# A change to a kernel

A Trainium2 kernel in raw Bass for eight cores. Each change is traced through the code before it is run; then its result is given, and at the end why.

## The inputs

From the reference program:

~~~python
D_MODEL = 2048
BATCH = 4
SEQ = 2048
DEPTH = 1
DEC_BATCH = 128
DEC_SEQ = 8
D_MIX = D_MODEL
D_A = (3 * D_MIX) // 8
D_B = (3 * D_MIX) // 8
D_X = D_MIX - D_A - D_B
H_A = 4
HD_A = D_A // H_A
CHUNK_A = 128
H_B = 4
DV_B = D_B // H_B
DK_B = DV_B // 2
D_BK = H_B * DK_B
GATE_RANK = 16
GATE_TAU = 16.0
CHUNK_B = 64
H_X = 4
HD_X = D_X // H_X
N_MEM = 256
EPS = 1e-6
IN_WIDTHS = (D_A, D_A, D_A, D_BK, D_BK, D_B, GATE_RANK, D_B, D_X, D_X)
D_IN = sum(IN_WIDTHS)
def setup_inputs(seed: int = 0) -> dict:
    key = jax.random.key(seed)
    ks = jax.random.split(key, 20)
    f32 = jnp.float32
    nrm = lambda k, s: jax.random.normal(k, s, f32)
    return {
        "x_prompt": nrm(ks[0], (BATCH, SEQ, D_MODEL)),
        "x_sample": nrm(ks[1], (DEC_BATCH, DEC_SEQ, D_MODEL)),
        "mem_prompt": nrm(ks[2], (BATCH, N_MEM, D_MODEL)),
        "state_gla": nrm(ks[3], (DEPTH, DEC_BATCH, H_B, DK_B, DV_B)),
        "cache_mem_k": nrm(ks[4], (DEPTH, DEC_BATCH, N_MEM, H_X, HD_X)),
        "cache_mem_v": nrm(ks[5], (DEPTH, DEC_BATCH, N_MEM, H_X, HD_X)),
        "norm_w": 1.0 + 0.02 * nrm(ks[6], (DEPTH, D_MODEL)),
        "w_in": nrm(ks[7], (DEPTH, D_MODEL, D_IN)) * D_MODEL ** -0.5,
        "a_vnorm_w": 1.0 + 0.02 * nrm(ks[8], (DEPTH, D_A)),
        "a_ws": nrm(ks[9], (DEPTH, H_A, CHUNK_A, CHUNK_A)) * CHUNK_A ** -0.5,
        "a_bs": 0.02 * nrm(ks[10], (DEPTH, H_A, CHUNK_A)),
        "b_wa": nrm(ks[11], (DEPTH, GATE_RANK, D_BK)) * GATE_RANK ** -0.5,
        "b_ba": 0.02 * nrm(ks[12], (DEPTH, D_BK)),
        "b_onorm_w": 1.0 + 0.02 * nrm(ks[13], (DEPTH, DV_B)),
        "mem_norm_w": 1.0 + 0.02 * nrm(ks[14], (DEPTH, D_MODEL)),
        "w_mem_kv": nrm(ks[15], (DEPTH, D_MODEL, 2 * D_X)) * D_MODEL ** -0.5,
        "w_out": nrm(ks[16], (DEPTH, D_MIX, D_MODEL)) * D_MIX ** -0.5,
        "final_norm_w": 1.0 + 0.02 * nrm(ks[17], (D_MODEL,)),
    }
~~~

## The kernel

This version passes the check below. Parts that the changes do not touch are left out, as marked.

~~~python
import numpy as np
from contextlib import ExitStack
import concourse.bass as bass
import concourse.mybir as mybir
from concourse.bass_utils import run_bass_kernel_spmd
F32 = mybir.dt.float32
BF16 = mybir.dt.bfloat16
AF = mybir.ActivationFunctionType
ALU = mybir.AluOpType
AX = mybir.AxisListType
D = 2048
DIN = 5648
EPS = 1e-6
NT = 1152
C_AU, C_AV, C_AG = 0, 768, 1536
# ... lines 16 to 27 stand in the diff
         "bg0": ("in", C_BG, 384, 2, ("kv_mm", "k", 2)), "bg1": ("in", C_BG + 384, 384, 3, ("kv_mm", "v", 0, 1)),
         "x2": ("in", C_XQ + 768, 256, 0, ("kv_mm", "v", 1, 1)), "ag1": ("in", C_AG + 384, 384, 1, ("g_mm", "xg", 1, 2)),
# ... lines 30 to 42 left out
class Book:
# ... lines 44 to 47 left out
    def up(self, name, *key, by=1):
        self.count[name] = self.count.get(name, 0) + by
        assert (name,) + key not in self.noted, (name,) + key
        self.noted[(name,) + key] = self.count[name]
        return by
    def at(self, name, *key):
        return 1 if self.known is None else self.known.noted[(name,) + key]
    def last(self, name):
        return 16 if self.known is None else self.known.count[name]
# ... lines 57 to 62 left out
def program(book):
    nc = bass.Bass("TRN2", target_bir_lowering=False)
    up, at, last = book.up, book.at, book.last
    dr = {}
    def din(name, shape):
        dr[name] = nc.dram_tensor(name, list(shape), F32, kind="ExternalInput").ap()
    def dout(name, shape):
# ... lines 70 to 84 stand in the diff
        place = {"at": base}
        def sb(name, shape, dt):
            n = int(np.prod(shape[1:])) * (4 if dt == F32 else 2)
            t = nc.alloc_sbuf_tensor_at(name, list(shape), dt, offset=place["at"])
            place["at"] += (n + 31) // 32 * 32
            assert place["at"] <= nc.sbuf_usable_end, name
            return t
        def area(start):
            place["at"] = start
        P = [es.enter_context(nc.psum_tensor(f"P{i}", [128, 512], F32)) for i in range(6)]
        T = [es.enter_context(nc.psum_tensor(f"T{i}", [128, 1024], BF16)) for i in range(2)]
# ... lines 96 to 98 left out
        ident = sb("ident", [128, 128], BF16)
# ... lines 100 to 102 left out
        normw = sb("normw_c", [128, 16], F32)
        memw = sb("memw_c", [128, 16], F32)
# ... lines 105 to 108 left out
        rw = sb("rw", [128, 16, 16], BF16)
# ... lines 110 to 115 left out
        nss = sb("nss", [128, 20], F32); nms = sb("nms", [128, 20], F32); nrs = sb("nrs", [128, 20], F32)
        oss = sb("oss", [128, 9, 4], F32); oms = sb("oms", [128, 9, 4], F32); ors = sb("ors", [128, 9, 4], F32)
# ... lines 118 to 127 stand in the diff
        branchT = sb("branchT", [128, 16, NT], BF16)
        W0 = place["at"]
        W = [sb(f"W{i}", [128, 16, 384], BF16) for i in range(4)]
        K0 = place["at"]
        area(BR0)
        preT = sb("preT", [128, 16, 1024], BF16)
        ex_p = [sb(f"ex_p{i}", [128, 512], F32) for i in range(2)]
# ... lines 135 to 154 stand in the diff
        ex = {n: [sb(f"{n}{i}", [128, 384], F32) for i in range(2)] for n in ("exg", "ce")}
        area(K0)
        kin = sb("kin", [128, 6, NT], BF16)
        kout = sb("kout", [128, 3, NT], BF16)
# ... lines 159 to 227 left out
        area(H0)
        ysl = [sb(f"ysl{i}", [128, D], F32) for i in range(2)]
        wf_b = sb("wf_b", [128, D], F32)
        scale = 128.0 ** -0.5
# ... lines 232 to 237 stand in the diff
            held = {}
            ring = {"banks": [0, 1, 2, 3, 4, 5], "next": 0}
            def free(b):
                if b in held:
                    name, *key = held.pop(b)
                    pe.wait_ge(S[name], at(name, *key))
            def banks(*bs):
                ring["banks"], ring["next"] = list(bs), 0
            def take(what):
                b = ring["banks"][ring["next"] % len(ring["banks"])]
                ring["next"] += 1
                free(b)
                bank_of[what] = b
                return b
# ... lines 252 to 262 left out
            def tok(b, act_T, t0, w, c0, n, name, *key):
# ... lines 264 to 270 stand in the diff
            def rows_tr(i):
                pe.wait_ge(S["xsb"], at("xsb", i))
                for half in range(2):
                    free(f"T{half}")
                    for k in range(8):
                        src = x_tok[:, i, :] if i < 8 else xsb[i % 2][:] if i < 17 else mxsb[i - 17][:]
                        kk = half * 8 + k
                        ins = pe.transpose(out=T[half][:, k * 128:(k + 1) * 128], in_=src[:, kk * 128:(kk + 1) * 128], identity=ident[:])
                    ins.then_inc(S["xtr"], up("xtr", i, half))
# ... lines 280 to 296 stand in the diff
                for c in range(3):
                    bz = take(("z", g, b, c))
                    pe.matmul(P[bz][:, 0:n], lhsT=bwa[0:17, c * 128:(c + 1) * 128], rhs=rT[0:17, t0:t0 + n], start=True,
                              stop=True).then_inc(S["z_mm"], up("z_mm", g, b, c))
                    held[bz] = ("sp", g, b, c)
            def keys(g, b, c, w):
                t0, n = (PB if g == "p" else TB)[b]
                bk = take(("k", g, b, c))
                feat(bk, 128, preT if g == "p" else hT, t0, n, w, c * 128, "k_mm", g, b, c)
                held[bk] = ("kout", g, b, c)
            def gate(name, c, b):
# ... lines 308 to 312 left out
                held[bg] = ("gu", c, b) if name == "au" else ("sg", name, c, b)
            def fill(items):
                for name, c, b in items:
                    gate(name, c, b)
# ... lines 317 to 366 stand in the diff
            for c, b in main_blocks():
                t0, n = TB[b]
                bq = take(("q", b, c))
# ... lines 370 to 372 left out
            pe.wait_ge(S["Ma"], at("Ma", 14))
            pe.wait_ge(S["Md"], at("Md", 15))
            sA, sB = take("SA"), take("SB")
            for h in range(4):
                for c, r0, rn in PIECES[h]:
                    dst = P[sB][r0:r0 + rn, 0:192] if c == 2 else P[sA][r0:r0 + rn, c * 192:(c + 1) * 192]
# ... lines 379 to 428 left out
            def out_tr(ci):
                free("T0")
                pe.wait_ge(S["ob"], at("ob", ci, 3))
                src = obs if ci == 8 else ob
# ... lines 433 to 447 left out
            for s in range(16):
# ... lines 449 to 458 left out
                for h in range(4):
                    for c, r0, rn in PIECES[h]:
                        dst = P[uB][r0:r0 + rn, 0:192] if c == 2 else P[uA][r0:r0 + rn, c * 192:(c + 1) * 192]
# ... lines 462 to 615 left out
                        mix(8)
# ... lines 617 to 644 stand in the diff
                    if i >= 2:
                        act.wait_ge(S["G"], at("G", *zs[i - 2]))
# ... lines 647 to 660 stand in the diff
            def silu(name, c, b):
                t0, n = TB[b]
                act.wait_ge(S["g_mm"], at("g_mm", name, c, b))
                act.activation(out=branchT[:, GATE_K[name] + c, t0:t0 + n], in_=P[bank_of[name, c, b]][:, 0:n], func=AF.Silu
# ... lines 665 to 668 left out
                        silu(name, c, b)
# ... lines 670 to 695 stand in the diff
            for j, (c, b) in enumerate(main_blocks()):
                t0, n = TB[b]
# ... lines 698 to 704 stand in the diff
            for j, (c, b) in enumerate(main_blocks()):
                t0, n = TB[b]
# ... lines 707 to 709 left out
                else:
                    act.wait_ge(S["kout"], at("kout", "m", *main_blocks()[7 + j][::-1]))
                act.activation(out=ex["exg"][i][:], in_=G[:, c, t0:t0 + n], func=AF.Exp, scale=1.0 / 16).then_inc(S["exq"], up("exq", b, c))
            act.wait_ge(S["exq"], at("exq", 2, 2))
            for half in range(2):
                for j, t in enumerate((8, 0, 1, 2, 3, 4, 5, 6, 7)):
                    act.wait_ge(S["v_mm"], at("v_mm", half, t))
                    act.copy(out=vb[:, t, half * 384:(half + 1) * 384], in_=P[bank_of["v", half, t]][:, 0:384]).then_inc(S["vb"], up("vb", half, t))
                    if half == 1 and j in (4, 6):
                        square(17 + (j - 4) // 2)
            for c in range(4):
                for b in range(3):
                    t0, n = TB[b]
                    act.wait_ge(S["xq_mm"], at("xq_mm", c, b))
                    if c == 0 and b == 0:
                        act.wait_ge(S["xsb"], at("xsb", 18))
                    act.copy(out=qxT[:, c, t0:t0 + n], in_=P[bank_of["xq", c, b]][:, 0:n]).then_inc(S["qx"], up("qx", c, b))
# ... lines 727 to 737 left out
            def o_squares(ci):
                act.wait_ge(S["so_mm" if ci == 8 else "o_mm"], at("so_mm", 15) if ci == 8 else at("o_mm", ci))
                dst = obs if ci == 8 else ob
# ... lines 741 to 816 left out
            for q in (1, 3):
                act.activation(out=ysl[0][:, q * 512:(q + 1) * 512], in_=ysl[0][:, q * 512:(q + 1) * 512], func=AF.Copy,
                               scale=yrs[:, 8:9]).then_inc(S["yss"], up("yss", 9, q))
        def dve_program(dve):
            def features(i):
                if i < 8:
                    dst, t0, w = preT, i * 128, normw
                elif i < 17:
                    dst, t0, w = hT, (i - 8) * 128, normw
                else:
                    dst, t0, w = hmT, (i - 17) * 128, memw
                for half in range(2):
                    dve.wait_ge(S["xtr"], at("xtr", i, half))
# ... lines 830 to 903 stand in the diff
                t0, n = TB[b]
                j = 3 * b + c
                pk = P[bank_of["k", "m", b, c]]
                dve.wait_ge(S["k_mm"], at("k_mm", "m", b, c))
                dve.wait_ge(S["exk"], at("exk", b, c))
                for p in (2 * c, 2 * c + 1):
                    dve.scalar_tensor_tensor(out=kin[:, p, t0:t0 + n], in0=pk[:, 0:n], scalar=pm[:, p:p + 1], in1=ex["exg"][j % 2][:],
                                             op0=ALU.mult, op1=ALU.mult).then_inc(S["kin"], up("kin", b, p))
                dve.wait_ge(S["exe"], at("exe", b, c))
                dve.tensor_tensor(out=kout[:, c, t0:t0 + n], in0=pk[:, 0:n], in1=ex["ce"][j % 2][:], op=ALU.mult).then_inc(S["kout"], up("kout", "m", b, c))
            for c, b in main_blocks():
# ... lines 915 to 918 left out
                dve.scalar_tensor_tensor(out=qin[:, c, t0:t0 + n], in0=P[bank_of["q", b, c]][:, 0:n], scalar=96.0 ** -0.5, in1=ex["exg"][i][:],
                                         op0=ALU.mult, op1=ALU.mult).then_inc(S["qin"], up("qin", b, c))
            dve.wait_ge(S["S_mm"], at("S_mm"))
            dve.tensor_copy(out=Sst[:, 0:2, :].rearrange("p c e -> p (c e)"), in_=P[bank_of["SA"]][:, 0:384]).then_inc(S["Sst"], up("Sst", -1, 0))
            dve.tensor_copy(out=Sst[:, 2, :], in_=P[bank_of["SB"]][:, 0:192]).then_inc(S["Sst"], up("Sst", -1))
# ... lines 924 to 932 left out
            def masked(ci):
                dst, msk = (sTs, maskS) if ci == 8 else (sTb[ci % 2], maskT)
# ... lines 935 to 937 left out
            def o_scale(ci):
                dst = obs if ci == 8 else ob
# ... lines 940 to 943 left out
            def o_gate(ci):
                dve.wait_ge(S["o_tr"], at("o_tr", ci))
                dst = branchT[:, 6:12, ci * 128:(ci + 1) * 128]
# ... lines 947 to 958 left out
            for s in range(16):
# ... lines 960 to 962 left out
                for c in range(3):
                    src = P[bank_of["uB", s]][:, 0:192] if c == 2 else P[bank_of["uA", s]][:, c * 192:(c + 1) * 192]
# ... lines 965 to 968 left out
            def state(ci):
                dve.wait_ge(S["st_mm"], at("st_mm", ci))
                dve.wait_ge(S["Sb"], at("Sb", ci))
                for c in range(3):
                    src = P[bank_of["cB", ci]][:, 0:192] if c == 2 else P[bank_of["cA", ci]][:, c * 192:(c + 1) * 192]
# ... lines 974 to 1037 left out
            def xp_gate(g, h):
                dve.wait_ge(S["xp_pv"], at("xp_pv", g, h))
                dst = branchT[:, 12 + h, g * 512:(g + 1) * 512]
# ... lines 1041 to 1056 left out
            def mixed(t):
                bias = biasS if t == 8 else biasT
                for half in range(2):
                    dve.wait_ge(S["mx_mm"], at("mx_mm", t, half))
                    src = P[bank_of["mx", t, half]][:, 0:384].rearrange("p (c i) -> p c i", c=3)
                    dst = branchT[:, half * 3:half * 3 + 3, t * 128:(t + 1) * 128]
# ... lines 1063 to 1065 left out
            for t in range(9):
                dve.wait_ge(S["vrs"], at("vrs", t))
                for half in range(2):
                    src, w = P[bank_of["av", t, half]][:, 0:384], wv_b[:, half * 384:(half + 1) * 384]
# ... lines 1070 to 1104 left out
            for q in (0, 2):
                dve.wait_ge(S["yn"], at("yn", "w", q))
                dve.tensor_scalar(out=ysl[0][:, q * 512:(q + 1) * 512], in0=ysl[0][:, q * 512:(q + 1) * 512], scalar1=yrs[:, 8:9], scalar2=None,
                                  op0=ALU.mult).then_inc(S["yn"], up("yn", 8, q))
        def pool_program(pool):
            def load(name):
                src, c0, n, slot, before = SLABS[name]
                if before is not None:
                    pool.wait_ge(S[before[0]], at(*before))
                pool.dma_start(out=W[slot][:, :, 0:n], in_=wview[src][:, :, c0:c0 + n]).then_inc(S[f"w{slot}"], up(f"w{slot}", name, by=16))
            def rows(i):
# ... lines 1116 to 1119 left out
                pool.tensor_tensor(out=nrs[:, i:i + 1], in0=nms[:, i:i + 1], in1=mhalf[:, 0:1], op=ALU.pow).then_inc(S["nrs"], up("nrs", i))
                pool.wait_ge(S["nrs"], at("nrs", i))
# ... lines 1122 to 1137 stand in the diff
            pool.memset(resets[:], 1.0).then_inc(S["cst"], up("cst", "resets"))
            pool.wait_ge(S["cst"], at("cst", "resets"))
# ... lines 1140 to 1146 left out
            pool.tensor_copy(out=ident[:], in_=ident_f[:]).then_inc(S["cst"], up("cst", "ident"))
# ... lines 1148 to 1159 left out
                               channel_multiplier=-1).then_inc(S["cst"], up("cst", "blockmask"))
# ... lines 1161 to 1166 stand in the diff
            for name in ("q", "v0", "v1"):
                load(name)
            for c, b in main_blocks():
                t0, n = TB[b]
                j = 3 * b + c
                pool.wait_ge(S["G"], at("G", "m", b, c))
# ... lines 1173 to 1179 stand in the diff
                ins = pool.tensor_tensor(out=dst[:, 0:np_].rearrange("p (m i) -> p m i", m=m),
                                         in0=G[:, c, t0 + 127:t0 + np_:128].unsqueeze(2).broadcast_to([128, m, 128]),
                                         in1=G[:, c, t0:t0 + np_].rearrange("p (m i) -> p m i", m=m), op=ALU.subtract)
# ... lines 1183 to 1306 left out
            for t in range(9):
                pool.wait_ge(S["vss"], at("vss", t, 1))
                pool.tensor_tensor(out=vsum[:, t:t + 1], in0=vss[:, t, 0:1], in1=vss[:, t, 1:2], op=ALU.add).then_inc(S["vsum"], up("vsum", t))
# ... lines 1310 to 1314 left out
            for t in range(9):
                if t < 8:
                    pool.wait_ge(S["yss"], at("yss", t))
                else:
                    pool.wait_ge(S["yss"], at("yss", 8, 2))
                    pool.tensor_tensor(out=yss[:, 8:9], in0=yss[:, 8:9], in1=yss[:, 9:10], op=ALU.add).then_inc(S["yms"], up("yms", 8, 0))
                    pool.wait_ge(S["yms"], at("yms", 8, 0))
                    pool.tensor_tensor(out=yss[:, 8:9], in0=yss[:, 8:9], in1=yss[:, 10:11], op=ALU.add).then_inc(S["yms"], up("yms", 8, 1))
                    pool.wait_ge(S["yms"], at("yms", 8, 1))
                    pool.wait_ge(S["yss"], at("yss", 8, 3))
                    pool.tensor_tensor(out=yss[:, 8:9], in0=yss[:, 8:9], in1=yss[:, 11:12], op=ALU.add).then_inc(S["yms"], up("yms", 8, 2))
                    pool.wait_ge(S["yms"], at("yms", 8, 2))
                pool.tensor_scalar(out=yms[:, t:t + 1], in0=yss[:, t:t + 1], scalar1=1.0 / D, scalar2=EPS, op0=ALU.mult, op1=ALU.add
                                   ).then_inc(S["yms"], up("yms", t))
                pool.wait_ge(S["yms"], at("yms", t))
                pool.tensor_tensor(out=yrs[:, t:t + 1], in0=yms[:, t:t + 1], in1=mhalf[:, 0:1], op=ALU.pow).then_inc(S["yrs"], up("yrs", t))
# ... lines 1331 to 1351 stand in the diff
            sp.wait_ge(S["qin"], at("qin", 2, 2))
            sp.dma_start(out=mxf1[:], in_=dr["mem"][128:256, :]).then_inc(S["mx1"], up("mx1", by=16))
            def load_state(s):
                if s >= 5:
                    sp.wait_ge(S[f"so{s % 5}"], at(f"so{s % 5}", s - 5))
                sp.dma_start(out=S0f[s % 5][:], in_=dr["s0"][s].rearrange("(c p) e -> p c e", c=3)).then_inc(S[f"s0{s % 5}"], up(f"s0{s % 5}", s, by=16))
# ... lines 1358 to 1360 left out
            for j in range(8):
                sp.wait_ge(S["kst"], at("kst", j))
                dst = dr["mkT"][j * 128:(j + 1) * 128, :] if j < 4 else dr["mv"][(j % 2) * 128:(j % 2 + 1) * 128, ((j - 4) // 2) * 256:((j - 4) // 2 + 1) * 256]
                sp.dma_start(out=dst, in_=kst[j][:]).then_inc(S["kvo"], up("kvo", j, by=16))
            for s in range(16):
# ... lines 1366 to 1368 left out
                sp.dma_start(out=dr["ss"][s].rearrange("(c p) e -> p c e", c=3), in_=S0f[s % 5][:]).then_inc(S[f"so{s % 5}"], up(f"so{s % 5}", s, by=16))
            sp.wait_ge(S["Sst"], at("Sst", 7, 2))
            sp.dma_start(out=dr["sp"].rearrange("(c p) e -> p c e", c=3), in_=Sst[:]).then_inc(S["spo"], up("spo", by=16))
# ... lines 1372 to 1376 left out
            for t in range(2):
                src = dr["xp"][t * 128:(t + 1) * 128, :]
# ... lines 1379 to 1383 left out
            for t in range(9):
                if t + 2 < 9:
                    sp.wait_ge(S["yss"], at("yss", t))
                    src = dr["xp"][(t + 2) * 128:(t + 3) * 128, :] if t + 2 < 8 else dr["xs"]
# ... lines 1388 to 1408 left out
def kernel(x_prompt, x_sample, mem_prompt, state_gla, cache_mem_k, cache_mem_v,
# ... lines 1410 to 1419 left out
    wsT = np.ascontiguousarray(a_s.transpose(2, 0, 1))
    wsTs = np.zeros((128, 4, 128), np.float32)
    for s in range(16):
        wsTs[8 * s:8 * s + 8, :, 8 * s:8 * s + 8] = wsT[0:8, :, 0:8]
# ... lines 1424 to 1430 stand in the diff
        "w_mem_kv": f(w_mem_kv).reshape(D, 1024), "w_out": f(w_out).reshape(D, D), "final_norm_w": f(final_norm_w).reshape(1, D),
    }
    zeros_pre = np.zeros((1024, D), np.float32)
# ... lines 1434 to 1469 left out
~~~

## The check

Each version is built for the chip and then run in the instruction-level simulator with its race detector on. The run must end, and the outputs must be finite and agree with the reference within bounds. A version can fail by a data race, a semaphore race, a deadlock, NaN or inf, wrong values, a read of memory that it has not written, or a refusal by the build. The simulator fills memory that was never written with NaN and refuses most reads of bytes that still belong to an earlier tile.

## Change 1, to the kernel above

~~~diff
--- before.py
+++ after.py
@@ -16,12 +16,14 @@
 C_BQ, C_BK, C_BV, C_BR, C_BG = 2304, 2688, 3072, 3840, 3856
 C_XQ = 4624
 TB = [(0, 384), (384, 384), (768, 384)]
-PB = [(0, 512), (512, 512)]
+PB = [(0, 512), (512, 256), (768, 256)]
+PRE_ROWS = (4, 5, 6, 7, 2, 3, 0, 1)
+KP_GROUPS = [((0, 1), (2,)), ((0, 1, 2),), ((0, 1, 2),)]
 PIECES = [[(0, 0, 96)], [(0, 96, 32), (1, 0, 64)], [(1, 64, 64), (2, 96, 32)], [(2, 0, 96)]]
 HEAD = [[(0, 0)], [(1, 0), (2, 1)], [(3, 1), (4, 2)], [(5, 2)]]
 PIECE_ROWS = [(0, 96), (96, 32), (0, 64), (64, 64), (96, 32), (0, 96)]
 KPERM = np.concatenate([np.arange(256), np.arange(288, 384), np.arange(256, 288)])
-SLABS = {"k": ("in", C_BK, 384, 0, None), "q": ("in", C_BQ, 384, 1, ("M_mm", 15)), "v0": ("in", C_BV, 384, 2, ("M_mm", 15)),
+SLABS = {"k": ("k", 0, 384, 0, None), "q": ("in", C_BQ, 384, 1, ("M_mm", 15)), "v0": ("in", C_BV, 384, 2, ("M_mm", 15)),
          "v1": ("in", C_BV + 384, 384, 3, ("M_mm", 15)), "x0": ("in", C_XQ, 384, 0, ("k_mm", "m", 2, 2)),
          "x1": ("in", C_XQ + 384, 384, 1, ("q_mm", 2, 2)), "kv0": ("kv", 0, 384, 2, ("v_mm", 0, 7)),
          "kv1": ("kv", 384, 384, 3, ("v_mm", 1, 7)), "kv2": ("kv", 768, 256, 0, ("xq_mm", 2, 2)),
@@ -70,15 +72,15 @@
         dr[name] = nc.dram_tensor(name, list(shape), F32, kind="ExternalOutput").ap()
     din("xp", [1024, D]); din("xpre", [1024, D]); din("xs", [128, D]); din("mem", [256, D])
     din("s0", [16, 384, 192]); din("ckT", [16, 512, 256]); din("cv", [16, 256, 512])
-    din("normw", [128, 16]); din("memw", [128, 16]); din("w_in", [D, DIN]); din("a_vnorm_w", [1, 768])
+    din("normw", [128, 16]); din("memw", [128, 16]); din("w_in", [D, DIN]); din("w_k", [128, 16, 384]); din("w_r", [128, 16, 16]); din("a_vnorm_w", [1, 768])
     din("wsT", [128, 4, 128]); din("wsTs", [128, 4, 128]); din("biasT", [128, 6, 128]); din("biasS", [128, 6, 128])
     din("bwa", [17, 384]); din("b_onorm_w", [1, 192])
     din("w_mem_kv", [D, 1024]); din("w_out", [D, D]); din("final_norm_w", [1, D])
     dout("yp", [1024, D]); dout("ys", [128, D]); dout("mkT", [512, 256]); dout("mv", [256, 512])
     dout("sp", [384, 192]); dout("ss", [16, 384, 192]); dout("cvs", [128, 768])
-    wview = {"in": dr["w_in"].rearrange("(k p) c -> p k c", p=128), "kv": dr["w_mem_kv"].rearrange("(k p) c -> p k c", p=128)}
+    wview = {"in": dr["w_in"].rearrange("(k p) c -> p k c", p=128), "kv": dr["w_mem_kv"].rearrange("(k p) c -> p k c", p=128), "k": dr["w_k"]}
     wout_v = dr["w_out"].rearrange("(k p) c -> p k c", p=128)
-    TILES = [(dr["xpre"], t) for t in range(8)] + [(dr["xp"], t) for t in range(8)] + [(dr["xs"], 0)]
+    TILES = [(dr["xpre"], t) for t in PRE_ROWS] + [(dr["xp"], t) for t in range(8)] + [(dr["xs"], 0)]
     with ExitStack() as es:
         S = Sems(nc, es)
         base = (nc.sbuf_base + 31) // 32 * 32
@@ -118,10 +120,11 @@
         vss = sb("vss", [128, 9, 2], F32); vsum = sb("vsum", [128, 16], F32); vms = sb("vms", [128, 16], F32); vrs = sb("vrs", [128, 16], F32)
         yss = sb("yss", [128, 12], F32); yms = sb("yms", [128, 16], F32); yrs = sb("yrs", [128, 16], F32)
         amx = sb("amx", [128, 12, 4], F32); anb = sb("anb", [128, 12, 4], F32); asm = sb("asm", [128, 12, 4], F32); ars = sb("ars", [128, 12, 4], F32)
-        gend = sb("gend", [128, 4], F32)
+        gend = sb("gend", [128, 9], F32)
         dec = sb("dec", [128, 3, 24], F32)
         H0 = place["at"]
         ident_f = sb("ident_f", [128, 128], F32)
+        xf_pre = [sb(f"xf{i}", [128, D], F32) for i in range(3, 7)]
         area(H0)
         hT = sb("hT", [128, 16, NT], BF16)
         BR0 = place["at"]
@@ -135,20 +138,20 @@
         area(BR0)
         M = sb("M", [128, 16, 384], BF16)
         hmT = sb("hmT", [128, 16, 256], BF16)
-        kob_p = sb("kob_p", [128, 8, 384], BF16)
         area(W0 + 12288)
         x_tok = sb("x_tok", [128, 8, D], BF16)
         ws_f = sb("ws_f", [128, 4, 128], F32)
         wss_f = sb("wss_f", [128, 4, 128], F32)
         area(K0)
-        xf = [sb(f"xf{i}", [128, D], F32) for i in range(3)]
+        xf = [sb(f"xf{i}", [128, D], F32) for i in range(3)] + xf_pre
         xsb = [sb(f"xsb{i}", [128, D], BF16) for i in range(2)]
         rT = sb("rT", [17, NT], F32)
         gte = [sb(f"gte{i}", [128, 512], F32) for i in range(2)]
         gtl = [sb(f"gtl{i}", [128, 512], F32) for i in range(2)]
         G0 = place["at"]
         G_p = sb("G_p", [128, 3, 1024], F32)
-        kout_p = sb("kout_p", [128, 3, 1024], BF16)
+        kout_p = sb("kout_p", [128, 3, 512], BF16)
+        kob_p = sb("kob_p", [128, 8, 384], BF16)
         junk = sb("junk", [128, D], BF16)
         area(G0)
         G = sb("G", [128, 3, NT], F32)
@@ -232,6 +235,8 @@
         bank_of = {}
         def main_blocks():
             return [(c, b) for b in range(3) for c in range(3)]
+        def xbuf(i):
+            return i if i < 7 else (i - 7) % 3
         def tile_of(n):
             return n * 128
         def pe_program(pe):
@@ -264,7 +269,8 @@
                 for k in range(16):
                     ins = pe.matmul(P[b][:, 0:n], lhsT=act_T[:, k, t0:t0 + 128], rhs=w[:, k, c0:c0 + n], start=(k == 0), stop=(k == 15))
                 ins.then_inc(S[name], up(name, *key))
-            def warm(b, n):
+            def warm(n):
+                b = ring["banks"][ring["next"] % len(ring["banks"])]
                 free(b)
                 for i in range(n):
                     pe.matmul(P[b][:, 0:512], lhsT=ident[:], rhs=ones_b[:], start=True, stop=True)
@@ -280,17 +286,13 @@
                     held[f"T{half}"] = ("hT", i, half)
             def decay(g, b):
                 t0, n = (PB if g == "p" else TB)[b]
-                hi = 4 * b + 3 if g == "p" else (8 + 3 * b + 2)
+                hi = (3, 5, 7)[b] if g == "p" else (8 + 3 * b + 2)
                 pe.wait_ge(S["hT"], at("hT", hi, 1))
                 br = take(("r", g, b))
                 for k in range(16):
                     ins = pe.matmul(P[br][0:16, 0:n], lhsT=rw[:, k, :], rhs=(preT if g == "p" else hT)[:, k, t0:t0 + n], start=(k == 0), stop=(k == 15))
                 ins.then_inc(S["r_mm"], up("r_mm", g, b))
                 held[br] = ("rT", g, b)
-                if g == "p":
-                    warm((br + 1) % 3, 4)
-                else:
-                    warm((br + 1) % 6, 4 if b == 0 else 8)
             def z(g, b):
                 t0, n = (PB if g == "p" else TB)[b]
                 pe.wait_ge(S["rT"], at("rT", g, b))
@@ -317,50 +319,78 @@
             pe.wait_ge(S["cst"], at("cst", "ident"))
             pe.wait_ge(S["cst"], at("cst", "ones_b"))
             for i in range(4):
-                warm(5, 24 if i == 1 else 8)
+                warm(12)
                 rows_tr(i)
-            warm(5, 6)
+            warm(6)
             pe.wait_ge(S["w_r"], at("w_r"))
             pe.wait_ge(S["cdma"], last("cdma"))
-            banks(0, 1, 2)
+            def kp_tr(b):
+                pe.wait_ge(S["kout"], at("kout", "p", b, 2))
+                t0, n = PB[b]
+                k0 = 256 if b == 2 else 0
+                for j, cs in enumerate(KP_GROUPS[b]):
+                    tb = (j + b) % 2
+                    free(f"T{tb}")
+                    for t in range(n // 128):
+                        for i, c in enumerate(cs):
+                            at0 = (t * len(cs) + i) * 128
+                            ins = pe.transpose(out=T[tb][:, at0:at0 + 128], in_=kout_p[:, c, k0 + t * 128:k0 + (t + 1) * 128], identity=ident[:])
+                    ins.then_inc(S["kp_tr"], up("kp_tr", b, j))
+                    held[f"T{tb}"] = ("kob_p", b, j)
             decay("p", 0)
+            warm(4)
             z("p", 0)
+            warm(8)
             wk = slab("k")
-            banks(3, 4, 5)
-            for c in range(3):
-                keys("p", 0, c, wk)
-                rows_tr(4 + c)
-            rows_tr(7)
-            banks(0, 1, 2)
-            warm(0, 8)
+            keys("p", 0, 0, wk)
+            rows_tr(4)
+            keys("p", 0, 1, wk)
+            rows_tr(5)
+            keys("p", 0, 2, wk)
             decay("p", 1)
+            rows_tr(6)
             z("p", 1)
+            kp_tr(0)
             for c in range(3):
                 keys("p", 1, c, wk)
-            warm(0, 14)
+            rows_tr(7)
+            warm(6)
+            decay("p", 2)
+            warm(4)
+            kp_tr(1)
+            z("p", 2)
+            for c in range(3):
+                keys("p", 2, c, wk)
             rows_tr(8)
-            banks(3, 4, 5, 0, 1, 2)
-            for c in range(3):
-                warm(0, 8)
-                rows_tr(9 + c)
-                free(f"T{c % 2}")
-                pe.wait_ge(S["kout"], at("kout", "p", 1, c))
-                for t in range(8):
-                    ins = pe.transpose(out=T[c % 2][:, t * 128:(t + 1) * 128], in_=kout_p[:, c, t * 128:(t + 1) * 128], identity=ident[:])
-                ins.then_inc(S["kp_tr"], up("kp_tr", c))
-                held[f"T{c % 2}"] = ("kob_p", c)
-            pe.wait_ge(S["kob_p"], at("kob_p", 2))
-            for k in range(16):
-                b = take(("M", k))
-                for t in range(8):
+            def m_part(k, t0, t1):
+                if t0 == 0:
+                    take(("M", k))
+                b = bank_of["M", k]
+                for t in range(t0, t1):
                     ins = pe.matmul(P[b][:, 0:384], lhsT=x_tok[:, t, k * 128:(k + 1) * 128], rhs=kob_p[:, t, :], start=(t == 0), stop=(t == 7))
-                ins.then_inc(S["M_mm"], up("M_mm", k))
-                held[b] = ("Ma" if k % 2 == 0 else "Md", k)
-                if k % 3 == 2:
-                    rows_tr(12 + k // 3)
-            for b in range(3):
-                decay("m", b)
-                z("m", b)
+                if t1 == 8:
+                    ins.then_inc(S["M_mm"], up("M_mm", k))
+                    held[b] = ("Ma" if k % 2 == 0 else "Md", k)
+            pe.wait_ge(S["kob_p"], at("kob_p", 1, 0))
+            for k in range(3):
+                m_part(k, 0, 6)
+            kp_tr(2)
+            rows_tr(9)
+            pe.wait_ge(S["kob_p"], at("kob_p", 2, 0))
+            for k in range(3):
+                m_part(k, 6, 8)
+            for k in range(2, 16):
+                if k > 2:
+                    m_part(k, 0, 8)
+                if k % 2 == 0:
+                    rows_tr(9 + k // 2)
+                if k in (6, 12):
+                    decay("m", k // 6 - 1)
+                if k in (8, 14):
+                    z("m", (k - 2) // 6 - 1)
+            decay("m", 2)
+            warm(8)
+            z("m", 2)
             for c, b in main_blocks():
                 keys("m", b, c, wk)
             w = slab("q")
@@ -617,28 +647,38 @@
         def act_program(act):
             def square(i):
                 if i < 17:
-                    act.wait_ge(S[f"x{i % 3}"], at(f"x{i % 3}", i))
+                    act.wait_ge(S[f"x{xbuf(i)}"], at(f"x{xbuf(i)}", i))
                     if i:
                         act.wait_ge(S["ss"], at("ss", i - 1))
-                    out, src = junk[:], xf[i % 3]
+                    out, src = junk[:], xf[xbuf(i)]
                 else:
                     act.wait_ge(S[f"mx{i - 17}"], at(f"mx{i - 17}"))
                     out, src = mxsb[i - 17][:], (mxf0, mxf1)[i - 17]
                     act.wait_ge(S["exq"], at("exq", 2, 2))
                 act.activation(out=out, in_=src[:], func=AF.Square, accum_out=nss[:, i:i + 1]).then_inc(S["ss"], up("ss", i))
-            zs = [("p", b, c) for b in range(2) for c in range(3)] + [("m", b, c) for b in range(3) for c in range(3)]
+            zs = [("p", b, c) for b in range(3) for c in range(3)] + [("m", b, c) for b in range(3) for c in range(3)]
             def r_copy(g, b):
                 t0, n = (PB if g == "p" else TB)[b]
                 act.wait_ge(S["r_mm"], at("r_mm", g, b))
                 if g == "p" and b == 0:
                     act.wait_ge(S["cst"], at("cst", "rT"))
                 if g == "m":
-                    act.wait_ge(S["z_mm"], at("z_mm", "p", 1, 2))
+                    act.wait_ge(S["z_mm"], at("z_mm", "p", 2, 2))
                 act.copy(out=rT[0:16, t0:t0 + n], in_=P[bank_of["r", g, b]][0:16, 0:n]).then_inc(S["rT"], up("rT", g, b))
             def softplus(g, b):
                 n = (PB if g == "p" else TB)[b][1]
+                def magnitude(c):
+                    i = zs.index((g, b, c))
+                    act.wait_ge(S["z_mm"], at("z_mm", g, b, c))
+                    if i >= 2:
+                        act.wait_ge(S["gtl"], at("gtl", *zs[i - 2]))
+                    act.activation(out=gte[i % 2][:, 0:n], in_=P[bank_of["z", g, b, c]][:, 0:n], func=AF.Abs).then_inc(S["zc"], up("zc", g, b, c))
+                magnitude(0)
+                magnitude(1)
                 for c in range(3):
                     i = zs.index((g, b, c))
+                    if c == 2:
+                        magnitude(2)
                     act.wait_ge(S["zc"], at("zc", g, b, c))
                     act.activation(out=gte[i % 2][:, 0:n], in_=gte[i % 2][:, 0:n], func=AF.Exp, scale=-1.0).then_inc(S["gte"], up("gte", g, b, c))
                     act.wait_ge(S["gte"], at("gte", g, b, c))
@@ -647,14 +687,20 @@
                     act.activation(out=gtl[i % 2][:, 0:n], in_=gte[i % 2][:, 0:n], func=AF.Ln, bias=1.0).then_inc(S["gtl"], up("gtl", g, b, c))
             def prefix_decay(b, c):
                 j = 3 * b + c
-                act.wait_ge(S["gend"], at("gend"))
+                t0, n = PB[b]
+                act.wait_ge(S["gend"], at("gend", b))
                 if j >= 2:
                     act.wait_ge(S["kout"], at("kout", "p", *divmod(j - 2, 3)))
-                act.activation(out=ex_p[j % 2][:], in_=G_p[:, c, b * 512:(b + 1) * 512], func=AF.Exp, scale=-1.0 / 16,
-                               bias=gend[:, c:c + 1]).then_inc(S["ex_p"], up("ex_p", b, c))
-            def kob_prefix(c):
-                act.wait_ge(S["kp_tr"], at("kp_tr", c))
-                act.copy(out=kob_p[:, :, c * 128:(c + 1) * 128], in_=T[c % 2][:].rearrange("p (t d) -> p t d", t=8)).then_inc(S["kob_p"], up("kob_p", c))
+                act.activation(out=ex_p[j % 2][:, 0:n], in_=G_p[:, c, t0:t0 + n], func=AF.Exp, scale=-1.0 / 16,
+                               bias=gend[:, 3 * b + c:3 * b + c + 1]).then_inc(S["ex_p"], up("ex_p", b, c))
+            def kob_prefix(b):
+                t0, n = PB[b]
+                nt = n // 128
+                for j, cs in enumerate(KP_GROUPS[b]):
+                    w = len(cs) * 128
+                    act.wait_ge(S["kp_tr"], at("kp_tr", b, j))
+                    act.copy(out=kob_p[:, t0 // 128:t0 // 128 + nt, cs[0] * 128:cs[0] * 128 + w],
+                             in_=T[(j + b) % 2][:, 0:nt * w].rearrange("p (t d) -> p t d", t=nt)).then_inc(S["kob_p"], up("kob_p", b, j))
             def m_scale(k):
                 act.wait_ge(S["M_mm"], at("M_mm", k))
                 act.activation(out=M[:, k, :], in_=P[bank_of["M", k]][:, 0:384], func=AF.Copy, scale=normw[:, k:k + 1]).then_inc(S["Ma"], up("Ma", k))
@@ -670,26 +716,36 @@
             for i in range(4):
                 square(i)
             r_copy("p", 0)
+            square(4)
             softplus("p", 0)
-            for i in range(4, 8):
-                square(i)
+            for c in range(3):
+                prefix_decay(0, c)
+            square(5)
+            square(6)
             r_copy("p", 1)
+            square(7)
             softplus("p", 1)
-            for b in range(2):
-                for c in range(3):
-                    prefix_decay(b, c)
-            for i in range(8, 11):
-                square(i)
+            kob_prefix(0)
             for c in range(3):
-                square(11 + c)
-                kob_prefix(c)
+                prefix_decay(1, c)
+            square(8)
+            r_copy("p", 2)
+            softplus("p", 2)
+            kob_prefix(1)
+            for c in range(3):
+                prefix_decay(2, c)
+            square(9)
+            kob_prefix(2)
             for k in range(0, 16, 2):
                 m_scale(k)
-                if k in (2, 6, 10):
-                    square(14 + (k - 2) // 4)
-            for b in range(3):
-                r_copy("m", b)
-                softplus("m", b)
+                if k <= 12:
+                    square(10 + k // 2)
+                if k in (6, 12):
+                    r_copy("m", k // 6 - 1)
+                if k in (8, 14):
+                    softplus("m", (k - 2) // 6 - 1)
+            r_copy("m", 2)
+            softplus("m", 2)
             act.wait_ge(S["G"], at("G", "m", 2, 2))
             act.activation(out=dec[:, :, 0:8], in_=G[:, :, 127:1024:128], func=AF.Exp, scale=1.0 / 16).then_inc(S["dec"], up("dec", "p"))
             act.activation(out=dec[:, :, 8:24], in_=G[:, :, 1031:1152:8], func=AF.Exp, scale=1.0 / 16).then_inc(S["dec"], up("dec", "s"))
@@ -698,7 +754,7 @@
                 if j >= 2:
                     act.wait_ge(S["kout"], at("kout", "m", *main_blocks()[j - 2][::-1]))
                 else:
-                    act.wait_ge(S["kob_p"], at("kob_p", 2))
+                    act.wait_ge(S["M_mm"], at("M_mm", 15))
                 act.activation(out=ex["exg"][j % 2][:], in_=G[:, c, t0:t0 + n], func=AF.Exp, scale=-1.0 / 16).then_inc(S["exk"], up("exk", b, c))
                 act.wait_ge(S["ce"], at("ce", b, c))
                 act.activation(out=ex["ce"][j % 2][:], in_=ex["ce"][j % 2][:], func=AF.Exp, scale=1.0 / 16).then_inc(S["exe"], up("exe", b, c))
@@ -830,74 +886,82 @@
                     dve.tensor_tensor(out=dst[:, half * 8:(half + 1) * 8, t0:t0 + 128], in0=T[half][:].rearrange("p (k i) -> p k i", k=8),
                                       in1=w[:, half * 8:(half + 1) * 8].unsqueeze(2).broadcast_to([128, 8, 128]),
                                       op=ALU.mult).then_inc(S["hT"], up("hT", i, half))
-            zs = [("p", b, c) for b in range(2) for c in range(3)] + [("m", b, c) for b in range(3) for c in range(3)]
-            def clamp(g, b, c):
-                n = (PB if g == "p" else TB)[b][1]
-                i = zs.index((g, b, c))
-                dve.wait_ge(S["z_mm"], at("z_mm", g, b, c))
-                if i >= 2:
-                    dve.wait_ge(S["gtl"], at("gtl", *zs[i - 2]))
-                dve.tensor_scalar(out=gte[i % 2][:, 0:n], in0=P[bank_of["z", g, b, c]][:, 0:n], scalar1=-40.0, scalar2=None,
-                                  op0=ALU.max).then_inc(S["zc"], up("zc", g, b, c))
+            zs = [("p", b, c) for b in range(3) for c in range(3)] + [("m", b, c) for b in range(3) for c in range(3)]
             def scan(g, b, c):
                 t0, n = (PB if g == "p" else TB)[b]
                 i = zs.index((g, b, c))
                 dve.wait_ge(S["gtl"], at("gtl", g, b, c))
-                dve.scalar_tensor_tensor(out=gtl[i % 2][:, 0:n], in0=P[bank_of["z", g, b, c]][:, 0:n], scalar=-1.0, in1=gtl[i % 2][:, 0:n],
-                                         op0=ALU.mult, op1=ALU.max).then_inc(S["sp"], up("sp", g, b, c))
+                dve.scalar_tensor_tensor(out=gtl[i % 2][:, 0:n], in0=P[bank_of["z", g, b, c]][:, 0:n], scalar=0.0, in1=gtl[i % 2][:, 0:n],
+                                         op0=ALU.min, op1=ALU.subtract).then_inc(S["sp"], up("sp", g, b, c))
                 dve.wait_ge(S["sp"], at("sp", g, b, c))
                 if g == "p":
-                    if b:
-                        dve.wait_ge(S["G"], at("G", g, 0, c))
                     dve.tensor_tensor_scan(out=G_p[:, c, t0:t0 + n], data0=ones_b[:, 0:n], data1=gtl[i % 2][:, 0:n],
-                                           initial=G_p[:, c, t0 - 1:t0] if b else 0.0, op0=ALU.mult, op1=ALU.subtract).then_inc(S["G"], up("G", g, b, c))
+                                           initial=0.0, op0=ALU.mult, op1=ALU.add).then_inc(S["G"], up("G", g, b, c))
                 else:
+                    if b == 0 and c == 0:
+                        dve.wait_ge(S["kp_tr"], last("kp_tr"))
                     dve.tensor_tensor_scan(out=G[:, c, t0:t0 + n], data0=resets[:, 1 if b == 2 else 0, :], data1=gtl[i % 2][:, 0:n],
-                                           initial=0.0, op0=ALU.mult, op1=ALU.subtract).then_inc(S["G"], up("G", g, b, c))
+                                           initial=0.0, op0=ALU.mult, op1=ALU.add).then_inc(S["G"], up("G", g, b, c))
             def gates(g, b):
-                clamp(g, b, 0)
-                clamp(g, b, 1)
-                scan(g, b, 0)
-                clamp(g, b, 2)
-                scan(g, b, 1)
-                scan(g, b, 2)
+                for c in range(3):
+                    scan(g, b, c)
+                if g == "p":
+                    t1 = PB[b][0] + PB[b][1] - 1
+                    dve.wait_ge(S["G"], at("G", "p", b, 2))
+                    if b == 0:
+                        dve.tensor_scalar(out=gend[:, 0:3], in0=G_p[:, :, t1], scalar1=1.0 / 16, scalar2=None, op0=ALU.mult).then_inc(S["gend"], up("gend", b))
+                    else:
+                        dve.wait_ge(S["gend"], at("gend", b - 1))
+                        dve.scalar_tensor_tensor(out=gend[:, 3 * b:3 * b + 3], in0=G_p[:, :, t1], scalar=1.0 / 16, in1=gend[:, 3 * b - 3:3 * b],
+                                                 op0=ALU.mult, op1=ALU.add).then_inc(S["gend"], up("gend", b))
             def prefix_key(b, c):
                 j = 3 * b + c
+                n = PB[b][1]
+                k0 = 256 if b == 2 else 0
                 dve.wait_ge(S["k_mm"], at("k_mm", "p", b, c))
                 dve.wait_ge(S["ex_p"], at("ex_p", b, c))
-                dve.tensor_tensor(out=kout_p[:, c, b * 512:(b + 1) * 512], in0=P[bank_of["k", "p", b, c]][:], in1=ex_p[j % 2][:],
+                if b:
+                    dve.wait_ge(S["kp_tr"], at("kp_tr", 0, 1))
+                dve.tensor_tensor(out=kout_p[:, c, k0:k0 + n], in0=P[bank_of["k", "p", b, c]][:, 0:n], in1=ex_p[j % 2][:, 0:n],
                                   op=ALU.mult).then_inc(S["kout"], up("kout", "p", b, c))
             dve.memset(pm[:], 0.0).then_inc(S["pm"], up("pm", "zero"))
             dve.wait_ge(S["pm"], at("pm", "zero"))
             for p, (r0, rn) in enumerate(PIECE_ROWS):
                 dve.memset(pm[r0:r0 + rn, p:p + 1], 1.0).then_inc(S["pm"], up("pm", p))
-            dve.wait_ge(S["cdma"], last("cdma"))
+            dve.wait_ge(S["nw"], last("nw"))
+            for i in range(4):
+                features(i)
+            gates("p", 0)
+            features(4)
+            features(5)
+            for c in range(3):
+                prefix_key(0, c)
+            features(6)
+            gates("p", 1)
+            features(7)
+            for c in range(3):
+                prefix_key(1, c)
+            gates("p", 2)
+            for c in range(3):
+                prefix_key(2, c)
+            features(8)
+            dve.wait_ge(S["ws"], last("ws"))
             dve.wait_ge(S["cst"], at("cst", "maskT"))
             dve.tensor_tensor(out=WT[:], in0=ws_f[:], in1=maskT[:].unsqueeze(1).broadcast_to([128, 4, 128]), op=ALU.mult).then_inc(S["WT"], up("WT", 0))
             dve.tensor_tensor(out=WTs[:], in0=wss_f[:], in1=maskT[:].unsqueeze(1).broadcast_to([128, 4, 128]), op=ALU.mult).then_inc(S["WT"], up("WT", 1))
-            for i in range(4):
-                features(i)
-            gates("p", 0)
-            for i in range(4, 8):
-                features(i)
-            gates("p", 1)
-            dve.wait_ge(S["G"], at("G", "p", 1, 2))
-            dve.tensor_scalar(out=gend[:, 0:3], in0=G_p[:, :, 1023], scalar1=1.0 / 16, scalar2=None, op0=ALU.mult).then_inc(S["gend"], up("gend"))
-            for b in range(2):
-                for c in range(3):
-                    prefix_key(b, c)
-            for i in range(8, 12):
-                features(i)
+            features(9)
             def m_scale(k):
                 dve.wait_ge(S["M_mm"], at("M_mm", k))
                 dve.tensor_scalar(out=M[:, k, :], in0=P[bank_of["M", k]][:, 0:384], scalar1=normw[:, k:k + 1], scalar2=None,
                                   op0=ALU.mult).then_inc(S["Md"], up("Md", k))
             for k in range(1, 16, 2):
                 m_scale(k)
-                if k in (1, 5, 7, 11, 13):
-                    features({1: 12, 5: 13, 7: 14, 11: 15, 13: 16}[k])
-            gates("m", 0)
-            gates("m", 1)
+                if k == 7:
+                    gates("m", 0)
+                if k == 13:
+                    gates("m", 1)
+                if k <= 13:
+                    features(10 + (k - 1) // 2)
             gates("m", 2)
             dve.wait_ge(S["pm"], last("pm"))
             for c, b in main_blocks():
@@ -1122,16 +1186,15 @@
                 if 10 <= i < 17:
                     pool.wait_ge(S["xtr"], at("xtr", i - 2, 1))
                 if i < 8:
-                    dst, src = x_tok[:, i, :], xf[i % 3]
+                    dst, src = x_tok[:, i, :], xf[xbuf(i)]
                 elif i < 17:
-                    dst, src = xsb[i % 2][:], xf[i % 3]
+                    dst, src = xsb[i % 2][:], xf[xbuf(i)]
                 else:
                     dst, src = mxsb[i - 17][:], (mxf0, mxf1)[i - 17]
                 pool.tensor_scalar(out=dst, in0=src[:], scalar1=nrs[:, i:i + 1], scalar2=1.0, op0=ALU.mult, op1=ALU.mult
                                    ).then_inc(S["xsb"], up("xsb", i))
             pool.memset(ones_f[:], 1.0).then_inc(S["cst"], up("cst", "ones_f"))
-            pool.dma_start(out=rw[:], in_=wview["in"][:, :, C_BR:C_BR + 16]).then_inc(S["w_r"], up("w_r", by=16))
-            load("k")
+            pool.dma_start(out=rw[:], in_=dr["w_r"]).then_inc(S["w_r"], up("w_r", by=16))
             pool.memset(ones_b[:], 1.0).then_inc(S["cst"], up("cst", "ones_b"))
             pool.memset(mhalf[:], -0.5).then_inc(S["cst"], up("cst", "mhalf"))
             pool.memset(rT[:], 1.0).then_inc(S["cst"], up("cst", "rT"))
@@ -1161,6 +1224,9 @@
             for i in range(8):
                 if i == 0:
                     pool.wait_ge(S["cst"], at("cst", "mhalf"))
+                if i == 3:
+                    pool.wait_ge(S["x3"], at("x3", 3))
+                    load("k")
                 rows(i)
             for i in range(8, 17):
                 rows(i)
@@ -1173,7 +1239,7 @@
                 if j >= 2:
                     pool.wait_ge(S["kout"], at("kout", "m", *main_blocks()[j - 2][::-1]))
                 else:
-                    pool.wait_ge(S["kp_tr"], at("kp_tr", 2))
+                    pool.wait_ge(S["M_mm"], at("M_mm", 15))
                 dst = ex["ce"][j % 2]
                 np_ = 384 if b < 2 else 256
                 m = np_ // 128
@@ -1331,21 +1397,21 @@
         def sp_program(sp):
             def load_rows(i):
                 src, t = TILES[i]
-                if i >= 3:
-                    sp.wait_ge(S["xsb"], at("xsb", i - 3))
-                if i == 4:
-                    sp.wait_ge(S["w0"], at("w0", "k"))
-                sp.dma_start(out=xf[i % 3][:], in_=src[t * 128:(t + 1) * 128, :]).then_inc(S[f"x{i % 3}"], up(f"x{i % 3}", i, by=16))
+                j = xbuf(i)
+                if i >= 7:
+                    sp.wait_ge(S["xsb"], at("xsb", i - 7 if i < 10 else i - 3))
+                sp.dma_start(out=xf[j][:], in_=src[t * 128:(t + 1) * 128, :]).then_inc(S[f"x{j}"], up(f"x{j}", i, by=16))
             load_rows(0)
+            sp.dma_start(out=normw[:], in_=dr["normw"]).then_inc(S["nw"], up("nw", by=16))
             load_rows(1)
-            sp.dma_start(out=normw[:], in_=dr["normw"]).then_inc(S["cdma"], up("cdma", "normw", by=16))
-            load_rows(2)
             sp.dma_start(out=memw[:], in_=dr["memw"]).then_inc(S["cdma"], up("cdma", "memw", by=16))
             sp.dma_start(out=wo_b[:], in_=dr["b_onorm_w"].partition_broadcast(128)).then_inc(S["cdma"], up("cdma", "wo", by=16))
             sp.dma_start(out=bwa[:], in_=dr["bwa"]).then_inc(S["cdma"], up("cdma", "bwa", by=16))
-            sp.dma_start(out=ws_f[:], in_=dr["wsT"]).then_inc(S["cdma"], up("cdma", "ws", by=16))
-            sp.dma_start(out=wss_f[:], in_=dr["wsTs"]).then_inc(S["cdma"], up("cdma", "wss", by=16))
-            for i in range(3, 17):
+            for i in range(2, 8):
+                load_rows(i)
+            sp.dma_start(out=ws_f[:], in_=dr["wsT"]).then_inc(S["ws"], up("ws", "t", by=16))
+            sp.dma_start(out=wss_f[:], in_=dr["wsTs"]).then_inc(S["ws"], up("ws", "s", by=16))
+            for i in range(8, 17):
                 load_rows(i)
             sp.wait_ge(S["G"], at("G", "m", 2, 2))
             sp.dma_start(out=mxf0[:], in_=dr["mem"][0:128, :]).then_inc(S["mx0"], up("mx0", by=16))
@@ -1424,7 +1490,8 @@
     heads = (np.arange(768) // 192).reshape(6, 128).T
     shared = {
         "normw": np.ascontiguousarray(f(norm_w).reshape(16, 128).T), "memw": np.ascontiguousarray(f(mem_norm_w).reshape(16, 128).T),
-        "w_in": w, "a_vnorm_w": f(a_vnorm_w).reshape(1, 768), "wsT": wsT, "wsTs": wsTs,
+        "w_in": w, "w_k": np.ascontiguousarray(w[:, C_BK:C_BK + 384].reshape(16, 128, 384).transpose(1, 0, 2)),
+        "w_r": np.ascontiguousarray(w[:, C_BR:C_BR + 16].reshape(16, 128, 16).transpose(1, 0, 2)), "a_vnorm_w": f(a_vnorm_w).reshape(1, 768), "wsT": wsT, "wsTs": wsTs,
         "biasT": np.ascontiguousarray(a_b[heads]), "biasS": np.ascontiguousarray(np.tile(a_b[:, 0:8], (1, 16))[heads]),
         "bwa": np.ascontiguousarray(np.concatenate([f(b_wa).reshape(16, 384), f(b_ba).reshape(1, 384)])[:, KPERM]),
         "b_onorm_w": f(b_onorm_w).reshape(1, 192),
~~~

### Trace

1. Hunks in order.
   - Constants: `PB` becomes three blocks (512, 256, 256). `PRE_ROWS` and `KP_GROUPS` are new, and slab `k` reads view `k`.
   - Inputs: `w_k` and `w_r` are declared, and `TILES` uses `PRE_ROWS`.
   - Buffers: `gend` grows to [128, 9], `xf3..6` are placed after `ident_f` at H0, `kob_p` moves into the G0 area, and `kout_p` shrinks to 512 columns.
   - PE: `xbuf` is added, `warm(n)` uses the next ring bank, and `decay`, `kp_tr` and `m_part` give a new issue order over banks 0-5.
   - ACT: Abs replaces the DVE clamp, `prefix_decay` and `kob_prefix` work per block, and the issue order is new.
   - DVE: `scan` has new ops, `gates` writes `gend`, and the issue order is new.
   - Pool: `load("k")` moves to i == 3, and the `ce` wait becomes `M_mm` 15.
   - SP: seven `xf` buffers; semaphores `nw` and `ws`.
   - Host: `w_k` and `w_r` are built.

2. Does the new arithmetic give the same decay? `scan` forms min(z, 0) - gtl, where gtl is ln(1 + exp(-|z|)). That is log-sigmoid, and the scan now adds it. Blocks run from the latest rows to the earliest: 4-7, then 2-3, then 0-1. `gend` for block b is its own total plus `gend[:, 3*b-3:3*b]`, which is the decay of all later tokens. The sum over tiles ignores order, and `x_tok[:, t]` pairs with `kob_p[:, t]`. The values are consistent.

3. Do `xf3..6` clash with `hT`? They occupy H0+512 to H0+33280, while `hT` covers H0 to H0+36864. The first `hT` write is `features(8)`. It waits for `xtr` 8, behind `xsb` 8, which Pool issues after rows 3 to 6. Each row's `nrs` depends on its square, so the reads of `xf3..6` precede that write. Loads 7, 8 and 9 wait for `xsb` 0, 1 and 2, and load 10 waits for `xsb` 7, the previous user of buffer 0.

4. Aliases past G0, in byte offsets: `G_p` 0-12288, `kout_p` to 15360, `kob_p` to 21504, `junk` to 25600. `G` ends at 13824 and the four `ex` tiles run to 19968, over `kout_p` and `kob_p`. Their first ACT and Pool writers now wait for `at("M_mm", 15)`, after the last read of `kob_p`. `G` waits for `last("kp_tr")`, four increments, which follows the reads of `kout_p` and, through the key chain, those of `G_p`.

5. Transposes: block 0 fills T0 with 4·2·128 = 1024 columns and T1 with 512. Block 1 puts 768 in T1 and block 2 puts 768 in T0. ACT reads `T[(j + b) % 2]`, the same tile, and the destinations `t0 // 128` are 0, 4 and 6. In `kout_p`, blocks 1 and 2 use columns 0-255 and 256-511 after waiting for `kp_tr` (0, 1). The shapes fit.

6. ACT's Abs: `magnitude(2)` needs `gtl` of zs[0] in block 0, which ACT produced at c == 0. `gte` therefore has an ordered reuse. DVE reads the z bank only after `gtl`, so the two readers of one bank do not meet.

7. Early PE order. `decay("p", 0)` takes bank 0, `z` takes banks 1-3, and `keys("p", 0, 0)` takes bank 4. Then come `rows_tr(4)`, `keys("p", 0, 1)` in bank 5, and `rows_tr(5)`. `rows_tr(5)` begins with `pe.wait_ge(S["xsb"], at("xsb", 5))`, so it needs Pool's `rows(5)`.

8. What does `rows(5)` need? `xsb` 5 scales by `nrs[:, 5:6]`, computed from `nms`, hence from `nss[:, 5:6]`, which only `square(5)` writes, incrementing `ss`. Four lines of `rows` are left out, but this data dependence is visible in the names it chains; a row scale cannot correctly precede its sum of squares. Squares 0-4 bring `ss` to 5 only, and the sixth increment is `square(5)` itself.

9. Where does ACT issue `square(5)`? The new order is `square(4)`, `softplus("p", 0)`, `prefix_decay(0, c)` for c = 0, 1, 2, then `square(5)`. By hand: c = 0 gives j = 0 and writes `ex_p[0]`; c = 1 gives j = 1 and writes `ex_p[1]`; c = 2 gives j = 2 and enters `if j >= 2:`. That waits for `kout` at `divmod(0, 3)`, key ("p", 0, 0), value 1. There are only two `ex_p` buffers, hence the wait. Since ACT's stream waits in order, `square(5)` sits behind it.

10. Who raises `kout` to 1? Its first increment is DVE's `prefix_key(0, 0)`. DVE's new order is `gates("p", 0)`, `features(4)`, `features(5)`, then `prefix_key(0, c)`. `features(5)` begins with `dve.wait_ge(S["xtr"], at("xtr", 5, half))`, and that increment comes from `rows_tr(5)` on PE.

11. Can anything break the ring? `gates("p", 0)` completes, because `softplus("p", 0)` precedes the stall. `features(4)` completes, because `square(4)` was issued before `softplus`. Then:
   - ACT at `prefix_decay(0, 2)` waits for `kout` 1;
   - DVE at `features(5)` waits for `xtr` of tile 5;
   - PE at `rows_tr(5)` waits for `xsb` 5;
   - Pool at `rows(5)` waits for tile 5's square, behind ACT's stalled wait.

   No other instruction increments `kout` or `ss` here. In the old order, squares 4-7 preceded every `prefix_decay`, which kept this ring open. The Trainium skill's page "Debugging Trainium Hangs" names an unsatisfiable set of semaphore waits as a usual cause of a kernel-level hang.

12. Remaining places, briefly. `normw` has its own `nw` wait on DVE before `features(0)`. `ws_f` and `wss_f` are waited for through `ws` before `WT`. `bwa` stays under `cdma`, which PE waits for before `z`. `load("k")` waits for `x3`, whose DMA has no wait before it on SP. `w_k` and `w_r` are arranged as [128, 16, n], matching the slices. None of these fails before step 11.

13. Weighing: the four-engine cycle comes from fixed program order and does not depend on timing; every schedule reaches it during the first prefix block. No earlier race or refusal shows in the printed lines. The forecast is a deadlock at `prefix_decay(0, 2)` against `features(5)`.

Verdict before the run: it deadlocks (chance of passing: 3 in 100).

### Result

The version deadlocked.

~~~text
DeadlockException: Deadlock detected!
simulate(): machine quiescent with 5 timeline(s) still parked — deadlock:
  Core 0: ACT waits for DVE, DVE waits for PE, PE waits for PL, PL waits for ACT.
  Core 0: ACT is stuck at I-5441 (EventSemaphore, just before kernel.py:694): kout (Sem112) is 0 and must be >= 1. DVE I-6211 (TensorTensor, kernel.py:925) would add 1, but comes 6 instructions after I-6205, where DVE is stuck; 17 more instructions would add to it.
  Core 0: DVE is stuck at I-6205 (EventSemaphore, just before kernel.py:886): xtr (Sem102) is 10 and must be >= 11. PE I-412 (Matmult, kernel.py:284) would add 1, but comes 9 instructions after I-403, where PE is stuck; 27 more instructions would add to it.
  Core 0: PE is stuck at I-403 (EventSemaphore, just before kernel.py:284): xsb (Sem101) is 5 and must be >= 6. PL I-7342 (TensorScalarPtr, kernel.py:1194) would add 1, but comes 5 instructions after I-7337, where PL is stuck; 13 more instructions would add to it.
  Core 0: PL is stuck at I-7337 (EventSemaphore, just before kernel.py:1181): ss (Sem184) is 5 and must be >= 6. ACT I-5445 (Activation, kernel.py:658) would add 1, but comes 4 instructions after I-5441, where ACT is stuck; 13 more instructions would add to it.
  Core 0: SP is stuck at I-7879 (EventSemaphore, just before kernel.py:1403): xsb (Sem101) is 5 and must be >= 8. PL I-7342 (TensorScalarPtr, kernel.py:1194) would add 1, but comes 5 instructions after I-7337, where PL is stuck; 13 more instructions would add to it.
~~~

## Trying a fix

Steps 8 to 11 found this ring: ACT waits for kout 1 (it is 0), DVE for xtr 11 (10), PE for xsb 6 (5), Pool for ss 6 (5). The repair must issue `square(5)` before `prefix_decay(0, 2)`; moving it ahead of the loop keeps both `ex_p` buffers guarded.

~~~diff
--- before.py
+++ after.py
@@ -719,7 +719,7 @@
             square(4)
             softplus("p", 0)
+            square(5)
             for c in range(3):
                 prefix_decay(0, c)
-            square(5)
             square(6)
             r_copy("p", 1)
~~~

With `square(5)` first, tile 5 reaches `features(5)`, so `prefix_key(0, 0)` can raise `kout`. Later blocks hold: `square(7)` precedes `prefix_decay(1, 2)`, and `prefix_key(2, 0)` precedes `features(8)`. No count changes, and `junk` stays ordered by `ss`. Bank reuse, with M over `preT` and G over `G_p`, traces clean through the last decay block. The remaining risk is a race or wrong values hidden in code that never ran. Chance of passing: 88 in 100.

The patched version passed the check.

The run confirms that the one moved line opens the ring and that no second fault shows in the simulator; the patched version was not run on a chip. It cures the fault, with counts and buffers unchanged. It gives up only that `prefix_decay(0, 0)` and `prefix_decay(0, 1)` could run before tile 5 has loaded. "The repair must issue `square(5)`" first is too strong: `prefix_key(0, 0)` placed before `features(5)` on DVE would also open the ring.

## Why change 1 failed

The deciding rule is that each engine's stream stops at its wait, so an increment queued behind that wait cannot help to satisfy it. The deadlock comes from the fixed issue order of each program together with the reuse wait on the two `ex_p` buffers. The old kernel had the same wait, but its squares 4-7 preceded every `prefix_decay`. A chip would hang too (not run).

The trace in hindsight. The forecast was right. Steps 9 to 11 decided it and hold. Step 8 inferred Pool's wait from data dependence because four lines of `rows` are left out; the message settles it. The message also confirms step 11's claim that tile 4 gets through, since `xtr` stands at 10. Steps 2 to 6 (decay values, `hT` overlap, aliases past G0, T banks, the Abs order) concern code other than the four waits of the ring. The failing run ends too early to settle them, while the patched version keeps those lines and passed. No second fault showed.

To carry over. When a change interleaves stages that earlier ran in batches on several engines, follow each buffer-reuse wait, such as one on a two-deep `ex_p`, through the producing engines' new order, and check that it does not lead back to an instruction queued behind that same wait.
